# A change to a kernel

A Trainium2 kernel in raw Bass. Each change is traced through the code before it is run; then its result is given, and at the end why.

## The inputs

From the reference program:

~~~python
D_MODEL = 1024
BATCH = 1
SEQ = 256
DEPTH = 1
D_FF = 2816
HEAD_DIM = 64
NSA_HEADS = 8
NSA_KV_GROUPS = 2
NSA_HPG = NSA_HEADS // NSA_KV_GROUPS
CMP_BLOCK = 32
CMP_STRIDE = 16
CMP_HIDDEN = 256
SEL_BLOCK = 64
SEL_TOP_N = 16
SEL_Q_BLOCK = 64
WINDOW = 512
WIN_Q_BLOCK = 128
FOX_HEADS = 8
FOX_Q_BLOCK = 128
MEM_LEN = 256
MEM_HEADS = 4
MEM_HEAD_DIM = D_MODEL // MEM_HEADS
NUM_BUCKETS = 32
MAX_DISTANCE = 128
RMS_EPS = 1e-6
NEG_INF = -1e30
FORCE_BONUS = 1e4
NSA_Q = NSA_HEADS * HEAD_DIM
NSA_KV = NSA_KV_GROUPS * HEAD_DIM
FOX_W = FOX_HEADS * HEAD_DIM
IN_SPLITS = (NSA_Q, NSA_KV, NSA_KV, NSA_KV, NSA_KV, NSA_KV, NSA_KV, 3 * NSA_HEADS,
             FOX_W, FOX_W, FOX_W, FOX_HEADS, D_MODEL, D_MODEL)
IN_WIDTH = NSA_Q + 6 * NSA_KV + 3 * NSA_HEADS + 3 * FOX_W + FOX_HEADS + 2 * D_MODEL
DEPTH_2 = 2
N_A_LAYERS = DEPTH_2 // 2
N_B_LAYERS = DEPTH_2 - N_A_LAYERS
RWKV_HEADS = D_MODEL // HEAD_DIM
GN_EPS = 64e-5
N_Q_HEADS = D_MODEL // HEAD_DIM
N_KV_HEADS = 2
def setup_inputs(seed=0):
    out = dict(first_inputs(seed))
    for name, value in second_inputs(seed + 1).items():
        if name != "x":
            out[name + "_2"] = value
    return out
def setup_inputs(seed=0):
    import zlib
    import numpy as np
    out = dict(_drawn_inputs(seed))
    spreads = {}
    factors = {'ffn1_norm': 4.266,
     'mix_norm': 4.044,
     'cmp_pos_k': 4.257,
     'mem_q_norm': 8.0,
     'mem_kv_norm': 8.0,
     'ffn2_norm': 5.422,
     'ln_mix_2': 2.677,
     'a_w1_2': 8.0,
     'a_w2_2': 8.0,
     'a_gn_g_2': 5.337,
     'a_gn_b_2': 4.672,
     'kv_norm_2': 8.0,
     'k_gain_2': 8.0,
     'b_q_gain_2': 8.0,
     'b_sinks_2': 45.44}
    for name, (base, spread) in spreads.items():
        noise = np.random.default_rng([zlib.crc32(name.encode()), seed]).standard_normal(out[name].shape)
        drawn = base * np.exp(spread * noise) if base else spread * noise
        out[name] = __import__('jax').numpy.asarray(drawn.astype(out[name].dtype))
    for name, factor in factors.items():
        out[name] = (out[name] * factor).astype(out[name].dtype)
    return out
~~~

## The kernel

This version passes the check below. Parts that the changes do not touch are left out, as marked.

~~~python
from contextlib import ExitStack
import numpy as np
import concourse.bass as bass
from concourse import mybir
P = 128
SEQ = 256
TT = SEQ // P
D = 1024
KC = D // P
HD = 64
D_FF = 2816
D_FF2 = 4 * D
HEADS = 8
GROUPS = 2
HPG = HEADS // GROUPS
CMP_STRIDE, CMP_BLOCK = 16, 32
NCMP = SEQ // CMP_STRIDE - 1
# ... lines 18 to 20 left out
PAIRS = RH // 2
C = 32
NCH = SEQ // C
# ... lines 24 to 32 stand in the diff
ALU = mybir.AluOpType
ACT = mybir.ActivationFunctionType
AX = mybir.AxisListType.X
# ... lines 36 to 41 left out
FIRST = {}
# ... lines 43 to 46 left out
TILES = _at
RAW = [FIRST[name] + n for name, count in (("cmp", 4), ("lora", 2)) for n in range(count)]
CUT = [g for g in range(TILES) if g not in RAW]
# ... lines 50 to 62 left out
    out, at = {}, 0
# ... lines 64 to 72 left out
        self.handle, self.total, self.base = handle, 0, 0
    def one(self, n=1):
        self.total += n
        return self.handle, n
# ... lines 77 to 85 left out
class Chain:
    def __init__(self, eng, signal):
        self.eng, self.steps = eng, signal
    def done(self, ins):
        ins.then_inc(*self.steps.one())
        self.eng.wait_ge(self.steps.handle, self.steps.total)
def build(nc, a, out, stop=None):
    ctx = ExitStack()
    with ctx:
# ... lines 95 to 97 left out
        def sig(name):
            if name not in signals:
                signals[name] = Signal(ctx.enter_context(nc.semaphore(name)))
            return signals[name]
        def sb(stack, name, shape, dtype=F32):
            return stack.enter_context(nc.sbuf_tensor(name, shape, dtype))
        def pair(stack, name, shape):
            return tuple(sb(stack, f"{name}_{part}{nc.next_id()}", shape, F32R) for part in ("hi", "lo"))
        def stage():
            for s in signals.values():
                s.base = s.total
# ... lines 109 to 115 stand in the diff
        e.stat = sb(ctx, "stat", [P, 8])
        e.ps = ctx.enter_context(nc.psum_tensor("ps", [P, 8, 512], F32))
        e.loaded = [Signal(ctx.enter_context(nc.semaphore(f"tile_loaded{i}"))) for i in range(RING)]
        e.tile_hi = Signal(ctx.enter_context(nc.semaphore("tile_hi_ready")))
        e.tile_lo = Signal(ctx.enter_context(nc.semaphore("tile_lo_ready")))
        e.tile_done = Signal(ctx.enter_context(nc.semaphore("tile_done")))
        e.f_dram = nc.dram_tensor("f_dram", [8, 512], F32, kind="Internal").ap()
        e.n_dram = nc.dram_tensor("n_dram", [NCH, RH, C, C], F32, kind="Internal").ap()
        e.t_dram = nc.dram_tensor("t_dram", [NCH, RH, C, C], F32, kind="Internal").ap()
        stages = [
            ("load", lambda: load_stage(e)),
            ("ffn1", lambda: ffn_stage(e, "ffn1", "ffn1_norm", D_FF, True)),
            ("mixer", lambda: mixer_section(e, ctx, stop)),
# ... lines 129 to 147 left out
def place_in_cut(g):
    return g - sum(r < g for r in RAW)
def feed(e, sp, upto):
    last = min(TILES, upto + RING)
    while e.issued < last:
# ... lines 153 to 194 stand in the diff
def product(pe, out, left, right, start, stop):
    pe.matmul(out, left[0], right[0], start=start, stop=False)
    pe.matmul(out, left[0], right[1], start=False, stop=False)
    return pe.matmul(out, left[1], right[0], start=False, stop=stop)
def cut(pair, *index):
    return tuple(part[index] for part in pair)
ALL = slice(None)
# ... lines 202 to 228 stand in the diff
            xs = e.x[:, t, half * 512:(half + 1) * 512]
            if scale == 1.0:
                dve.tensor_tensor(xs, e.ps[:, bank0 + 2 * t + half, :], xs, ALU.add)
            else:
                dve.scalar_tensor_tensor(out=xs, in0=e.ps[:, bank0 + 2 * t + half, :], scalar=scale, in1=xs,
                                         op0=ALU.mult, op1=ALU.add)
def split_scaled(e, act, dve, factor, dst, tmp, whole=None):
    turned, scaled, headed = e.sig("x_turned"), e.sig("x_scaled"), e.sig("x_hi_ready")
    def place(n):
        t, half = n // 2, n % 2
        return ALL, slice(4 * half, 4 * half + 4), span(t, P)
    if act is not None:
        for n in range(4):
            act.wait_ge(*scaled.at(n + 1))
            act.activation(dst[0][place(n)], tmp[:, n], ACT.Copy).then_inc(*headed.one())
        return
    for n in range(5):
# ... lines 246 to 249 left out
        if n >= 1:
            dve.wait_ge(*headed.at(n))
            dve.tensor_tensor(dst[1][place(n - 1)], tmp[:, n - 1], dst[0][place(n - 1)].bitcast(F32), ALU.subtract)
def norm_stage(e, gain, src=None, dst=None, plain=False):
    e.stage()
    nc = e.nc
    src = e.x if src is None else src
# ... lines 257 to 260 left out
    with nc.Block() as block, ExitStack() as stack:
# ... lines 262 to 264 left out
        def _(act):
            for t in range(TT):
                act.activation(xn[:, t, :], src[:, t, :], ACT.Square,
# ... lines 268 to 274 stand in the diff
        def _(dve):
            link = Chain(dve, chain)
# ... lines 277 to 281 left out
            for t in range(TT):
                dve.tensor_scalar(xn[:, t, :], src[:, t, :], e.stat[:, 6 + t:7 + t], None,
                                  ALU.mult).then_inc(*normed.one())
            if plain:
                for n in range(4):
                    t, half = n // 2, n % 2
                    dve.wait_ge(*turned.at(n + 1))
                    dve.tensor_tensor(dst[:, 4 * half:4 * half + 4, span(t, P)],
# ... lines 290 to 296 stand in the diff
                t, half = n // 2, n % 2
                if half == 0:
                    pe.wait_ge(*normed.at(t + 1))
                for k in range(4):
                    tr = pe.transpose(e.ps[:, n, span(k, P)], xn[:, t, span(4 * half + k, P)], const(e, "ident"))
                tr.then_inc(*turned.one())
def ffn_stage(e, section, gain, width, gated):
    with ExitStack() as stack:
        hT = e.pair(stack, "hT", [P, KC, SEQ])
        norm_stage(e, gain, None, hT)
        ffn_products(e, section, hT, width, gated)
def ffn_products(e, section, hT, width, gated):
    e.stage()
    nc = e.nc
    steps = width // 256
    per = 3 if gated else 2
    g0 = FIRST[section]
    depth = 3
# ... lines 315 to 323 stand in the diff
        tmp = e.sb(stack, f"gate{nc.next_id()}", [P, 2, 2 * SEQ])
        def slot(part, j):
            at = 2 * (j % depth)
            return part[:, at:at + 2, :].rearrange("p m n -> p (m n)")
        @block.sync
        def _(sp):
            feed(e, sp, g0 + per * steps)
        @block.tensor
        def _(pe):
            def down(j):
                pe.wait_ge(*hidden_ready.at(j + 1))
                row_to_natural(e, pe, down_tile(j), hid, 2 * (j % depth), 4, j == 0, j == steps - 1)
            for j in range(steps):
                if j >= 2:
# ... lines 338 to 346 stand in the diff
                tile_after(e, act, up_tile(j, 0))
                if j >= 2:
# ... lines 349 to 351 left out
                heads_before(e, act, up_tile(j, per - 2) + 1)
                act.wait_ge(*whole_ready.at(j + 1))
# ... lines 354 to 361 stand in the diff
                if gated:
                    tile_after(e, dve, up_tile(j, 1))
                else:
# ... lines 365 to 371 stand in the diff
                dve.tensor_tensor(slot(hid[1], j), whole[:, j % 2, :], slot(hid[0], j).bitcast(F32),
# ... lines 373 to 380 stand in the diff
    nc = e.nc
    by = {"scalar": e.sig("act_evacuated"), "vector": e.sig("dve_evacuated")}
    counts, order = {"scalar": 0, "vector": 0}, []
    for job in jobs:
        counts[job[3]] += 1
        order.append(counts[job[3]])
    def evacuate_all(eng, kind):
# ... lines 388 to 394 stand in the diff
        def _(sp):
            feed(e, sp, jobs[-1][0] + 1)
        @block.tensor
        def _(pe):
            for n, (g, product, src, _, _) in enumerate(jobs):
                if n >= 8:
                    pe.wait_ge(*by[jobs[n - 8][3]].at(order[n - 8]))
                product(e, pe, g, src, n % 8)
# ... lines 403 to 408 left out
def out_stage(e, section, src):
    e.stage()
    g0 = FIRST[section]
# ... lines 412 to 482 left out
def attention_stage(e, units, fillers=(), hT=None, wide=False):
# ... lines 484 to 491 left out
    with nc.Block() as block, ExitStack() as stack:
# ... lines 493 to 540 left out
        def _(act):
            for step in range(n + 1):
# ... lines 543 to 551 left out
                if step < len(fillers):
                    g, dst = fillers[step]
                    tile_after(e, act, g)
                    act.activation(dst, e.ps[:, 7, :], ACT.Copy).then_inc(*filled.one())
                u = step - 1
                if u >= 0:
# ... lines 558 to 561 left out
                    src = e.ps[:, 4:6, :].rearrange("p b n -> p (b n)")[:, 0:width]
                    act.activation(pT[:, u % 2, 0:width], src, ACT.Copy).then_inc(*copied.one())
# ... lines 564 to 627 left out
        m.o_nsa = e.pair(stack, "o_nsa", [P, 4, SEQ])
        m.o_fox = e.pair(stack, "o_fox", [P, 4, SEQ])
# ... lines 630 to 648 left out
def bias_stage(e, m):
    e.stage()
    nc = e.nc
    loaded, stored, back, table_done, cmp_done, copied, flipped = (
        e.sig(x) for x in ("load0", "load1", "load2", "bias_row_ready", "cmp_bias_ready", "bias_row_copied",
                           "bias_flipped"))
    with nc.Block() as block, ExitStack() as stack:
# ... lines 656 to 661 left out
        def _(sp):
            sp.dma_start(buckets[:, :], e.a.buckets).then_inc(*loaded.one(16))
            sp.dma_start(table[:, :], e.a.table).then_inc(*loaded.one(16))
            sp.dma_start(flip[:, :], e.a.flip).then_inc(*loaded.one(16))
# ... lines 666 to 670 left out
        def _(pe):
            pe.wait_ge(*loaded.at(48))
# ... lines 673 to 695 left out
def mixer_projections(e, m):
    g = FIRST["mix"]
    flat = lambda v: v.rearrange("p m n -> p (m n)")
    def to_pairs(act, bank):
        for kind in range(2):
            for group in range(GROUPS):
                src = bank[group * HD:(group + 1) * HD, kind * SEQ:(kind + 1) * SEQ]
                act.activation(m.pairs_kv[kind][0:HD, group, :], src, ACT.Copy)
                last = act.activation(m.pairs_kv[kind][HD:P, group, 0:SEQ - 1], src[:, 1:SEQ], ACT.Copy)
# ... lines 705 to 772 left out
def compress_stage(e, m):
    e.stage()
    nc = e.nc
    g0 = FIRST["cmp"]
    NB = GROUPS * NCMP
# ... lines 778 to 781 left out
    with nc.Block() as block, ExitStack() as stack:
        blocks = [e.sb(stack, f"cmp_blocks{n}", [P, 16, GROUPS, NCMP]) for n in range(2)]
        hidden = [e.sb(stack, f"cmp_hidden{n}", [P, 2, NB]) for n in range(2)]
# ... lines 785 to 788 left out
        def _(sp):
            feed(e, sp, g0 + 4)
        @block.tensor
        def _(pe):
            for kind in range(2):
# ... lines 794 to 806 stand in the diff
                mm = pe.matmul(e.ps[0:HD, 4, 0:NB], w2k[:, mt, :], hidden[0][:, mt, :], start=(mt == 0), stop=(mt == 1))
            mm.then_inc(*kc_done.one())
            pe.wait_ge(*gelu_done.at(2))
            for g in range(GROUPS):
                for mt in range(2):
                    mm = pe.matmul(e.ps[0:NCMP, 5, g * HD:(g + 1) * HD], hidden[1][:, mt, g * NCMP:(g + 1) * NCMP],
                                   w2v[:, mt, :], start=(mt == 0), stop=(mt == 1))
# ... lines 814 to 829 left out
        def _(act):
            for kind in range(2):
                tile_after(e, act, g0 + 2 * kind + 1)
                act.activation(hidden[kind][:, :, :], e.ps[:, 2 * kind:2 * kind + 2, 0:NB],
                               ACT.Gelu_apprx_tanh).then_inc(*gelu_done.one())
            act.wait_ge(*sub_ready.at(1))
            act.activation(pc[:, :, :, :].rearrange("p t h c -> p (t h c)"),
                           pc[:, :, :, :].rearrange("p t h c -> p (t h c)"), ACT.Exp).then_inc(*exp_done.one())
            heads_before(e, act, g0 + 5)
        @block.vector
        def _(dve):
            link = Chain(dve, chain)
            for kind in range(2):
                pos = small(e, "pos_k" if kind == 0 else "pos_v")
                for half in range(2):
                    src = m.pairs_kv[kind][:, :, 16 * half:16 * half + 240].rearrange("p g (c s) -> p s g c", s=16)[:, 0:16:2]
                    x = dve.tensor_tensor(
                        blocks[kind][:, 8 * half:8 * half + 8], src,
# ... lines 848 to 851 left out
            dve.tensor_copy(kcT[HD:P, :], e.ps[0:HD, 4, NCMP:NB]).then_inc(*kc_copied.one())
# ... lines 853 to 865 left out
            dve.tensor_tensor(rows, rows, over(st[:, 0, :]), ALU.subtract).then_inc(*sub_ready.one())
# ... lines 867 to 873 left out
            link.done(x)
            dve.tensor_tensor(rows, rows, over(st[:, 3, :]), ALU.mult).then_inc(*weights_ready.one())
            dve.wait_ge(*turned.at(1))
            dve.tensor_copy(m.pcT[:, :, :].rearrange("p h n -> p (h n)"),
                            e.ps[0:NCMP, 0:4, :].rearrange("p b n -> p (b n)"))
            rests_before(e, dve, g0 + 5)
def nsa_unit(e, m, t, i):
    keys, cols = keys_of(t)
    def scores(pe, banks):
        for kind in range(2):
            for g in range(GROUPS):
                mm = pe.matmul(banks[g][:, kind, 0:keys], m.q[g * HD:(g + 1) * HD, i, t * P:(t + 1) * P],
                               m.ksw[g * HD:(g + 1) * HD, kind, 0:keys], start=True, stop=True)
# ... lines 887 to 892 left out
    def values(pe, pT, out):
        lasts = []
        for g in range(GROUPS):
            dst = out[g * HD:(g + 1) * HD, 0:P]
            for kind in range(2):
                for kb in range(t + 1):
                    at = kind * P + g * HD
                    pe.matmul(dst, m.vsw[:, kb, at:at + HD], pT[:, 2 * g + kind, kb, :],
                              start=(kind == 0 and kb == 0), stop=False)
            lasts.append(pe.matmul(dst, m.vc[:, g, :], m.pcT[:, g * HPG + i, t * P:(t + 1) * P],
# ... lines 903 to 908 left out
def fox_unit(e, m, t, j):
    keys, cols = keys_of(t)
    minus = const(e, "minus_head").rearrange("p (h n) -> p h n", h=HEADS)
    def scores(pe, banks):
        for cc in range(2):
            for par in range(2):
                pair = 2 * j + cc
# ... lines 916 to 940 left out
def up_stage(e, m):
    e.stage()
    nc = e.nc
    g0 = FIRST["up"]
    sig_done, y_done, headed, chain = (e.sig(x) for x in ("sigmoid_done", "y_done", "x_hi_ready", "dve_step"))
    flat = lambda v: v.rearrange("p m n -> p (m n)")
    with nc.Block() as block, ExitStack() as stack:
        part = e.sb(stack, "y_fox", [P, 2, 512])
        y = e.sb(stack, "y_whole", [P, 2, 512])
        @block.sync
        def _(sp):
            feed(e, sp, g0 + 4)
        @block.scalar
        def _(act):
            heads_before(e, act, g0 + 1)
# ... lines 956 to 959 left out
            for n in range(4):
                heads_before(e, act, g0 + n + 1)
                act.wait_ge(*y_done.at(n + 1))
                act.activation(flat(m.hT[0][:, 2 * n:2 * n + 2, :]), y[:, n % 2, :], ACT.Copy).then_inc(*headed.one())
        @block.tensor
        def _(pe):
# ... lines 966 to 978 stand in the diff
            def rest(n):
                dve.wait_ge(*headed.at(n + 1))
                dve.tensor_tensor(flat(m.hT[1][:, 2 * n:2 * n + 2, :]), y[:, n % 2, :],
                                  flat(m.hT[0][:, 2 * n:2 * n + 2, :]).bitcast(F32), ALU.subtract)
            for n in range(4):
                tile_after(e, dve, g0 + n)
# ... lines 985 to 988 left out
                link.done(dve.tensor_tensor(part[:, n % 2, :], e.ps[:, 2 * (n % 2) + 1, :],
                                            flat(m.ab[:, 8 + 2 * n:10 + 2 * n, :]), ALU.mult))
                dve.tensor_tensor(y[:, n % 2, :], y[:, n % 2, :], part[:, n % 2, :], ALU.add).then_inc(*y_done.one())
# ... lines 992 to 1012 left out
def load_mem_stage(e, mem):
    e.stage()
    loaded = e.sig("load0")
    with e.nc.Block() as block:
        @block.sync
        def _(sp):
            sp.dma_start(mem[:, :, :], e.a.mem.rearrange("(t p) d -> p t d", p=P)).then_inc(*loaded.one(16))
            sp.wait_ge(*loaded.at(16))
# ... lines 1021 to 1058 left out
        w.before, w.bT, w.kmT = big(stack, "before", "bT", "kmT")
# ... lines 1060 to 1076 left out
def rwkv_projections(e, w):
# ... lines 1078 to 1083 left out
    xs = [(w.gT, w.aT, w.ldT)[n % 3] for n in range(6)]
    first = [FIRST["r"], FIRST["k"], FIRST["v"]]
    g_lora = FIRST["lora"]
    flat = lambda v: v.rearrange("p m n -> p (m n)")
    with nc.Block() as block:
# ... lines 1089 to 1093 left out
        def _(dve):
            h, xx = w.h, w.xx
            def mix(n):
                for k in range(KC):
                    x = dve.scalar_tensor_tensor(out=xs[n][:, k, :], in0=xx[:, k, :], scalar=mu[:, n, k:k + 1],
                                                 in1=h[:, k, :], op0=ALU.mult, op1=ALU.add)
                x.then_inc(*xs_ready.one())
            def rest(n):
                dve.wait_ge(*headed.at(n + 1))
                dve.tensor_tensor(w.mixed[n % 2][1][:, :, :], xs[n][:, :, :],
                                  w.mixed[n % 2][0][:, :, :].bitcast(F32), ALU.subtract).then_inc(*split.one())
            dve.tensor_tensor(xx[:, :, 1:SEQ], h[:, :, 0:SEQ - 1], h[:, :, 1:SEQ], ALU.subtract)
# ... lines 1106 to 1109 left out
            for n in range(3):
                for i in range(4):
                    rests_before(e, dve, first[n] + i + 1)
                    if i == 0:
                        mix(n + 1)
                    if i == 2 and n < 2:
                        rest(n + 1)
            mix(4)
            mix(5)
            rests_before(e, dve, g_lora + 2)
            rests_before(e, dve, g_lora + 3)
        @block.tensor
        def _(pe):
            for n in range(3):
                pe.wait_ge(*split.at(n + 1))
                for i in range(4):
                    j = 4 * n + i
# ... lines 1127 to 1141 stand in the diff
            for k in range(KC):
# ... lines 1143 to 1151 stand in the diff
            for mt in range(KC):
                mm = pe.matmul(e.ps[:, mt // 2, (mt % 2) * SEQ:(mt % 2 + 1) * SEQ], l2[0:64, 0, mt * P:(mt + 1) * P],
                               w.hid[0:64, 0, :], start=True, stop=True)
            mm.then_inc(*lora_out.one())
            for mt in range(KC):
                mm = pe.matmul(e.ps[:, 4 + mt // 2, (mt % 2) * SEQ:(mt % 2 + 1) * SEQ], l2[64:P, 0, mt * P:(mt + 1) * P],
                               w.hid[64:P, 0, :], start=True, stop=True)
            mm.then_inc(*lora_out.one())
            pe.wait_ge(*lora_copied.at(1))
            for mt in range(KC):
# ... lines 1162 to 1174 stand in the diff
                for i in range(4):
# ... lines 1176 to 1182 stand in the diff
                    else:
                        x = act.activation(flat((w.rT, w.kT)[n][:, 2 * i:2 * i + 2, :]), bank, ACT.Copy)
                    x.then_inc(*evacuated.one())
            act.wait_ge(*lora_in.at(1))
            act.activation(w.hid[0:64, 0, :], e.ps[0:64, 4, 0:SEQ], ACT.Tanh).then_inc(*lora_hidden.one())
            act.wait_ge(*lora_in.at(2))
# ... lines 1189 to 1195 stand in the diff
                for mt in range(KC):
# ... lines 1197 to 1203 stand in the diff
            heads_before(e, act, g_lora + 3)
def rwkv_prepare(e, w):
    e.stage()
    nc = e.nc
    (cum_ready, prev_ready, exps, kk_ready, squared, sums_done, clamped, root, inv_ready, spread, rk_ready,
     bonus_done, chain) = (e.sig(x) for x in (
# ... lines 1210 to 1213 left out
    before, cum, ep, em = w.before, w.cum, w.ep, w.em
# ... lines 1215 to 1221 left out
    with nc.Block() as block, ExitStack() as stack:
        inv = e.sb(stack, "kk_inverse", [RH, 2, SEQ])
        @block.vector
        def _(dve):
# ... lines 1226 to 1242 left out
            dve.tensor_tensor(all2(before), all2(cum), all2(w.ldT), ALU.subtract).then_inc(*prev_ready.one())
# ... lines 1244 to 1259 left out
        def _(act):
# ... lines 1261 to 1268 left out
            act.activation(all2(before), all2(before), ACT.Exp).then_inc(*exps.one())
# ... lines 1270 to 1301 left out
def rwkv_grams(e, w):
# ... lines 1303 to 1309 left out
    with nc.Block() as block:
        @block.tensor
        def _(pe):
# ... lines 1313 to 1323 left out
            for n in range(8):
                src = (w.bT, w.kmT)[n // 4]
                t, half = (n % 4) // 2, n % 2
                pe.wait_ge(*read.at(n + 1))
                bank = 4 + n if n < 4 else n - 4
# ... lines 1329 to 1355 left out
def rwkv_inverse(e, w):
    e.stage()
    v = rwkv_views(w)
    loaded, solved, stored, back, chain = (e.sig(x) for x in ("load0", "inverse_ready", "load1", "load2", "dve_step"))
    with e.nc.Block() as block:
        @block.sync
        def _(sp):
            sp.dma_start(v.n.rearrange("p j i -> p (j i)"), e.n_dram.rearrange("c h j i -> (c h) (j i)")).then_inc(*loaded.one(16))
# ... lines 1364 to 1372 left out
        def _(dve):
# ... lines 1374 to 1377 left out
            dve.wait_ge(*loaded.at(16))
# ... lines 1379 to 1386 left out
def rwkv_chunks(e, w):
# ... lines 1388 to 1390 left out
    z_ready, z_done, chain, loaded = (e.sig(x) for x in ("state_ready", "state_done", "dve_step", "load0"))
# ... lines 1392 to 1400 left out
    def copy_out(eng, copy, par, ch):
        b, rows = place(ch)
        eng.wait_ge(*w_done[par].at(ch + 1))
        copy(rhs[rows, par, :], e.ps[rows, par, :]).then_inc(*w_copied[par].one())
        eng.wait_ge(*u_done[par].at(ch + 1))
        if ch >= 1:
            eng.wait_ge(*y_done[par].at(ch))
        copy(u[rows, par, :], e.ps[rows, 2 + par, :]).then_inc(*u_copied[par].one())
    def copy_y(eng, copy, par, ch):
        eng.wait_ge(*y_done[par].at(ch + 1))
        copy(y[:, ch // 4, par], e.ps[:, 6 + par, :].rearrange("p (a d) -> p a d", d=HD)).then_inc(*y_copied[par].one())
    with e.nc.Block() as block, ExitStack() as stack:
        zsum = e.sb(stack, "state_sum", [P, PAIRS, HD])
        @block.sync
        def _(sp):
            lo, hi = ROWS_AT["gn_g"][0], ROWS_AT["gn_b"][1]
            sp.dma_start(w.before[:, :, :].rearrange("p m n -> p (m n)"), e.a.rows[:, lo:hi]).then_inc(*loaded.one(16))
            sp.wait_ge(*loaded.at(16))
# ... lines 1419 to 1482 left out
def rwkv_group_norm(e, w, dst):
# ... lines 1484 to 1492 left out
    with e.nc.Block() as block, ExitStack() as stack:
# ... lines 1494 to 1498 left out
        def _(dve):
# ... lines 1500 to 1503 left out
            dve.tensor_tensor(y, y, over(1), ALU.subtract).then_inc(*centred.one())
# ... lines 1505 to 1534 left out
def swa_section(e, stop):
    nc = e.nc
    with ExitStack() as stack:
# ... lines 1538 to 1541 left out
        s.o, kvT, hT = (e.pair(stack, name, [P, KC, SEQ]) for name in ("o_swa", "kvT", "hT"))
        norm_stage(e, "kv_norm", None, kvT)
        norm_stage(e, "ln_mix1", None, hT)
        swa_projections(e, s, kvT, hT)
        attention_stage(e, [swa_unit(e, s, t, j) for t in range(TT) for j in range(4)])
        out_stage(e, "wo2", s.o)
def swa_projections(e, s, kvT, hT):
    e.stage()
    g_kv, g_q = FIRST["kv"], FIRST["wq"]
# ... lines 1551 to 1556 left out
    with e.nc.Block() as block, ExitStack() as stack:
# ... lines 1558 to 1560 left out
        def _(sp):
            sp.dma_start(s.sinks[:, :], e.a.rows[:, slice(*ROWS_AT["sinks"])]).then_inc(*sinks_loaded.one(16))
            feed(e, sp, g_q + 4)
# ... lines 1564 to 1575 stand in the diff
                col_to_T(e, pe, g_q + n, hT, 1 + n)
            pe.wait_ge(*squared.at(1))
            pe.matmul(e.ps[0:RH, 7, 0:SEQ], head_sum[:, 0, :], sq[:, PAIRS, :], start=True, stop=True)
            for pair in range(PAIRS):
                if pair % 2 == 0:
                    pe.wait_ge(*squared.at(pair // 2 + 2))
                mm = pe.matmul(e.ps[0:RH, 6, 0:SEQ], head_sum[:, pair, :], sq[:, pair, :], start=(pair == 0), stop=(pair == PAIRS - 1))
# ... lines 1583 to 1585 left out
            for n in range(PAIRS + 1):
                which = 1 if n == PAIRS else 0
                mm = pe.matmul(e.ps[:, n // 2, n % 2 * SEQ:(n % 2 + 1) * SEQ], head_back[0:RH, n % PAIRS, :],
                               inv[:, 2, which, :], start=True, stop=True)
# ... lines 1590 to 1592 left out
        def _(act):
            tile_after(e, act, g_kv)
            act.activation(s.q[:, PAIRS, :], e.ps[:, 0, 0:SEQ], ACT.Copy).then_inc(*raw.one())
            act.activation(sq[:, PAIRS, :], e.ps[:, 0, 0:SEQ], ACT.Square).then_inc(*squared.one())
            act.activation(s.v[:, :, :], e.ps[:, 5, 0:SEQ].rearrange("p (t n) -> p t n", t=TT), ACT.Copy).then_inc(*raw.one())
            for n in range(4):
                tile_after(e, act, g_q + n)
                act.activation(flat(s.q[:, 2 * n:2 * n + 2, :]), e.ps[:, 1 + n, :], ACT.Copy).then_inc(*raw.one())
# ... lines 1601 to 1622 left out
def swa_unit(e, s, t, j):
# ... lines 1624 to 1638 left out
    def values(pe, pT, out):
        lasts = []
        for g in range(2):
# ... lines 1642 to 1645 left out
            lasts.append(mm)
        return lasts
    def store(link, out):
        return store_pair(link, cut(s.o, ALL, span(j, 2), span(t, P)), out.rearrange("p (c n) -> p c n", c=2))
    sink = s.sinks[:, :].rearrange("p (g c) -> p g c", g=2)[:, :, 2 * j:2 * j + 2]
# ... lines 1651 to 1657 stand in the diff
def column(v):
    return np.asarray(v).reshape(-1, P).T
# ... lines 1660 to 1664 left out
    half = n_heads // 2
    return np.concatenate([np.arange(h * HD, (h + 1) * HD) for i in range(half) for h in (i, i + half)])
def lay_out_stream(i):
    tiles = []
    def ffn(ups, down):
# ... lines 1670 to 1678 stand in the diff
    w_in = i["mix_w_in"][0]
    at, start = {}, 0
# ... lines 1681 to 1683 left out
        at[name] = np.arange(start, start + width)
# ... lines 1685 to 1688 left out
        for half in range(2):
# ... lines 1690 to 1692 left out
    tiles.extend(row_tiles(i["mix_w_out"][0]))
    cols(i["mem_w_kv"][0])
    cols(i["mem_w_q"][0])
    tiles.extend(row_tiles(i["mem_w_o"][0]))
# ... lines 1697 to 1736 left out
    for pair in range(PAIRS):
        for half in range(2):
# ... lines 1739 to 1786 left out
~~~

## The check

Each version is built for the chip and then run in the instruction-level simulator with its race detector on. The run must end, and the outputs must be finite and agree with the reference within bounds. A version can fail by a data race, a semaphore race, a deadlock, NaN or inf, wrong values, a read of memory that it has not written, or a refusal by the build. The simulator fills memory that was never written with NaN and refuses most reads of bytes that still belong to an earlier tile.

## Change 1, to the kernel above

~~~diff
--- before.py
+++ after.py
@@ -24,9 +24,11 @@
 RMS_EPS = 1e-6
 GN_EPS = 64e-5
 NEG = -1e30
+LAG = 2
 RING = 4
-SPLIT = 2
+SPLIT = 4
 TILE = 2048
+HALF = TILE // 2
 WIN = 128
 F32 = mybir.dt.float32
 F32R = mybir.dt.float32r
@@ -109,7 +111,7 @@
         e.sig, e.sb, e.stage, e.pair = sig, sb, stage, pair
         e.ring = sb(ctx, "ring", [P, RING, TILE])
         e.x = sb(ctx, "x_sb", [P, TT, D])
-        e.w_hi, e.w_lo = pair(ctx, "tile", [P, SPLIT, TILE])
+        e.w_hi, e.w_lo = pair(ctx, "tile", [P, SPLIT, HALF])
         e.hi_issued = e.lo_issued = 0
         e.const = sb(ctx, "const_sb", [P, CONST_N])
         e.small = sb(ctx, "small_sb", [P, SMALL_N])
@@ -153,42 +155,55 @@
         g = e.issued
         former = g - RING
         if former in RAW:
-            sp.wait_ge(e.tile_done.handle, former + 1)
+            multiplied(e, sp, former)
         elif former >= 0:
-            sp.wait_ge(e.tile_lo.handle, place_in_cut(former) + 1)
+            sp.wait_ge(e.tile_lo.handle, 2 * place_in_cut(former) + 2)
         sp.dma_start(e.ring[:, g % RING, :], e.a.stream[g]).then_inc(e.loaded[g % RING].handle, 16)
         e.issued += 1
-def may_split(n, g):
-    return n < len(CUT) and (n < SPLIT or CUT[n - SPLIT] <= g - 2) and (
-        CUT[n] - RING not in RAW or CUT[n] - RING <= g - 2)
+def multiplied(e, eng, g, half=1):
+    eng.wait_ge(e.tile_done.handle, 2 * g + half + 1)
+def may_split(n, done):
+    if n >= 2 * len(CUT):
+        return False
+    tile, before = CUT[n // 2], n - SPLIT
+    return (before < 0 or 2 * CUT[before // 2] + before % 2 < done) and (
+        tile - RING not in RAW or 2 * (tile - RING) + 1 < done)
 def heads_before(e, act, g):
-    while may_split(e.hi_issued, g):
+    heads_after(e, act, 2 * g - 1)
+def rests_before(e, dve, g):
+    rests_after(e, dve, 2 * g - 1)
+def heads_after(e, act, done):
+    while may_split(e.hi_issued, done):
         n = e.hi_issued
-        tile = CUT[n]
-        act.wait_ge(e.loaded[tile % RING].handle, 16 * (tile // RING + 1))
-        if n >= SPLIT:
-            act.wait_ge(e.tile_done.handle, CUT[n - SPLIT] + 1)
-        act.activation(e.w_hi[:, n % SPLIT, :], e.ring[:, tile % RING, :], ACT.Copy).then_inc(e.tile_hi.handle, 1)
+        tile, before = CUT[n // 2], n - SPLIT
+        if n % 2 == 0:
+            act.wait_ge(e.loaded[tile % RING].handle, 16 * (tile // RING + 1))
+        if before >= 0:
+            multiplied(e, act, CUT[before // 2], before % 2)
+        act.activation(e.w_hi[:, n % SPLIT, :], e.ring[:, tile % RING, span(n % 2, HALF)],
+                       ACT.Copy).then_inc(e.tile_hi.handle, 1)
         e.hi_issued += 1
-def rests_before(e, dve, g):
-    while may_split(e.lo_issued, g):
+def rests_after(e, dve, done):
+    while may_split(e.lo_issued, done):
         n = e.lo_issued
         dve.wait_ge(e.tile_hi.handle, n + 1)
-        dve.tensor_tensor(e.w_lo[:, n % SPLIT, :], e.ring[:, CUT[n] % RING, :], e.w_hi[:, n % SPLIT, :].bitcast(F32),
-                          ALU.subtract).then_inc(e.tile_lo.handle, 1)
+        dve.tensor_tensor(e.w_lo[:, n % SPLIT, :], e.ring[:, CUT[n // 2] % RING, span(n % 2, HALF)],
+                          e.w_hi[:, n % SPLIT, :].bitcast(F32), ALU.subtract).then_inc(e.tile_lo.handle, 1)
         e.lo_issued += 1
 def split_before(e, eng, g):
     (heads_before if eng is e.nc.scalar else rests_before)(e, eng, g)
 def tile_after(e, eng, g):
     split_before(e, eng, g + 1)
-    eng.wait_ge(e.tile_done.handle, g + 1)
-def arrived(e, pe, g, **dims):
-    n = place_in_cut(g)
+    multiplied(e, eng, g)
+def arrived(e, pe, g, half):
+    n = 2 * place_in_cut(g) + half
     pe.wait_ge(e.tile_lo.handle, n + 1)
-    return tuple(w[:, n % SPLIT, :].rearrange("p (k n) -> p k n", **dims) for w in (e.w_hi, e.w_lo))
-def arrived_raw(e, pe, g, k):
+    return e.w_hi[:, n % SPLIT, :], e.w_lo[:, n % SPLIT, :]
+def chunks_of(pair):
+    return tuple(part.rearrange("p (k n) -> p k n", k=KC) for part in pair)
+def arrived_raw(e, pe, g):
     pe.wait_ge(e.loaded[g % RING].handle, 16 * (g // RING + 1))
-    return e.ring[:, g % RING, :].rearrange("p (k n) -> p k n", k=k)
+    return e.ring[:, g % RING, :]
 def store_pair(link, dst, src):
     link.done(link.eng.tensor_copy(dst[0], src))
     return link.eng.tensor_tensor(dst[1], src, dst[0].bitcast(F32), ALU.subtract)
@@ -202,27 +217,29 @@
 def span(n, width):
     return slice(n * width, (n + 1) * width)
 def col_to_T(e, pe, g, src, bank):
-    w = arrived(e, pe, g, k=KC)
     for m in range(2):
+        w = chunks_of(arrived(e, pe, g, m))
         for k in range(KC):
-            mm = product(pe, e.ps[:, bank, span(m, SEQ)], cut(w, ALL, k, span(m, P)), cut(src, ALL, k, ALL),
+            mm = product(pe, e.ps[:, bank, span(m, SEQ)], cut(w, ALL, k, ALL), cut(src, ALL, k, ALL),
                          k == 0, k == KC - 1)
-    mm.then_inc(*e.tile_done.one())
+        mm.then_inc(*e.tile_done.one())
 def col_to_natural(e, pe, g, src, bank):
-    w = arrived(e, pe, g, k=KC)
+    arrived(e, pe, g, 1)
+    n = 2 * place_in_cut(g) % SPLIT
+    w = tuple(part[:, n:n + 2, :].rearrange("p m (k n) -> p m k n", k=KC) for part in (e.w_hi, e.w_lo))
     for t in range(TT):
         for k in range(KC):
-            mm = product(pe, e.ps[:, bank, span(t, 256)], cut(src, ALL, k, span(t, P)), cut(w, ALL, k, ALL),
-                         k == 0, k == KC - 1)
-    mm.then_inc(*e.tile_done.one())
+            mm = product(pe, e.ps[:, bank, span(t, 256)].rearrange("p (m n) -> p m n", m=2),
+                         cut(src, ALL, k, span(t, P)), cut(w, ALL, ALL, k, ALL), k == 0, k == KC - 1)
+    mm.then_inc(*e.tile_done.one(2))
 def row_to_natural(e, pe, g, src, k0, bank0, first, last):
-    w = arrived(e, pe, g, k=2)
     for k in range(2):
+        w = arrived(e, pe, g, k)
         for t in range(TT):
             for half in range(2):
                 mm = product(pe, e.ps[:, bank0 + 2 * t + half, :], cut(src, ALL, k0 + k, span(t, P)),
-                             cut(w, ALL, k, span(half, 512)), first and k == 0, last and k == 1)
-    mm.then_inc(*e.tile_done.one())
+                             cut(w, ALL, span(half, 512)), first and k == 0, last and k == 1)
+        mm.then_inc(*e.tile_done.one())
 def add_residual(e, dve, bank0, scale):
     for t in range(TT):
         for half in range(2):
@@ -268,7 +285,7 @@
                                accum_out=e.stat[:, t:t + 1]).then_inc(*squares.one())
             act.wait_ge(*mean.at(1))
             act.activation(e.stat[:, 4:6], e.stat[:, 2:4], ACT.Sqrt).then_inc(*root.one())
-            heads_before(e, act, e.tile_done.total + 1)
+            heads_after(e, act, e.tile_done.total)
             if not plain:
                 split_scaled(e, act, None, factor, dst, tmp)
         @block.vector
@@ -290,7 +307,7 @@
                                       e.ps[:, n, :].rearrange("p (k n) -> p k n", k=4), factor(half, t), ALU.mult)
             else:
                 split_scaled(e, None, dve, factor, dst, tmp)
-            rests_before(e, dve, e.tile_done.total + 1)
+            rests_after(e, dve, e.tile_done.total)
         @block.tensor
         def _(pe):
             for n in range(4):
@@ -315,9 +332,9 @@
     act_done, whole_ready, hi_ready, hidden_ready = (
         e.sig(x) for x in ("gate_ready", "hidden_whole_ready", "hidden_hi_ready", "hidden_ready"))
     def up_tile(j, which):
-        return g0 + (0 if j == 0 else per - 1 + per * (j - 1)) + which
+        return g0 + (per - 1) * j + max(j - LAG, 0) + which
     def down_tile(j):
-        return g0 + (per * steps - 1 if j == steps - 1 else (per - 1) * 2 + per * j)
+        return g0 + (per - 1) * min(j + LAG + 1, steps) + j
     with nc.Block() as block, ExitStack() as stack:
         hid = e.pair(stack, "hidden", [P, depth * 2, SEQ])
         whole = e.sb(stack, f"hidden_whole{nc.next_id()}", [P, 2, 2 * SEQ])
@@ -338,9 +355,10 @@
                     pe.wait_ge(*hidden_ready.at(j - 1))
                 for which in range(per - 1):
                     col_to_T(e, pe, up_tile(j, which), hT, 2 * (j % 2) + which)
-                if j >= 1:
-                    down(j - 1)
-            down(steps - 1)
+                if j >= LAG:
+                    down(j - LAG)
+            for j in range(steps - LAG, steps):
+                down(j)
         @block.scalar
         def _(act):
             for j in range(steps):
@@ -354,8 +372,8 @@
                 act.activation(slot(hid[0], j), whole[:, j % 2, :], ACT.Copy).then_inc(*hi_ready.one())
                 if j + 1 < steps:
                     heads_before(e, act, up_tile(j + 1, 0))
-            heads_before(e, act, down_tile(steps - 1))
-            heads_before(e, act, down_tile(steps - 1) + 1)
+            for j in range(steps - LAG, steps):
+                heads_before(e, act, down_tile(j) + 1)
         @block.vector
         def _(dve):
             for j in range(steps):
@@ -365,7 +383,7 @@
                     rests_before(e, dve, up_tile(j, 0) + 1)
                 dve.wait_ge(*act_done.at(j + 1))
                 if j >= depth:
-                    dve.wait_ge(e.tile_done.handle, down_tile(j - depth) + 1)
+                    multiplied(e, dve, down_tile(j - depth))
                 dve.tensor_tensor(whole[:, j % 2, :], e.ps[:, 2 * (j % 2) + 1, :] if gated else tmp[:, j % 2, :],
                                   tmp[:, j % 2, :], ALU.mult).then_inc(*whole_ready.one())
                 dve.wait_ge(*hi_ready.at(j + 1))
@@ -373,8 +391,8 @@
                                   ALU.subtract).then_inc(*hidden_ready.one())
                 if j + 1 < steps:
                     rests_before(e, dve, up_tile(j + 1, 0))
-            rests_before(e, dve, down_tile(steps - 1))
-            tile_after(e, dve, down_tile(steps - 1))
+            for j in range(steps - LAG, steps):
+                tile_after(e, dve, down_tile(j))
             add_residual(e, dve, 4, 0.5 if gated else 1.0)
 def project_stage(e, jobs, extra=None):
     e.stage()
@@ -388,7 +406,7 @@
         for n, (g, _, _, who, evacuate) in enumerate(jobs):
             split_before(e, eng, g + 1)
             if who == kind:
-                eng.wait_ge(e.tile_done.handle, g + 1)
+                multiplied(e, eng, g)
                 evacuate(eng, e.ps[:, n % 8, :]).then_inc(*by[kind].one())
     with nc.Block() as block:
         @block.sync
@@ -794,13 +812,13 @@
                 pe.wait_ge(*blocks_ready.at(kind + 1))
                 for half in range(2):
                     g = g0 + 2 * kind + half
-                    w = arrived_raw(e, pe, g, KC)
+                    w = arrived_raw(e, pe, g).rearrange("p (m k n) -> p m k n", m=2, k=KC)
                     for mt in range(2):
                         for k in range(KC):
-                            mm = pe.matmul(e.ps[:, 2 * kind + mt, 0:NB], w[:, k, mt * P:(mt + 1) * P],
+                            mm = pe.matmul(e.ps[:, 2 * kind + mt, 0:NB], w[:, mt, k, :],
                                            blocks[kind][:, 8 * half + k].rearrange("p g c -> p (g c)"),
                                            start=(half == 0 and k == 0), stop=(half == 1 and k == KC - 1))
-                    mm.then_inc(*e.tile_done.one())
+                    mm.then_inc(*e.tile_done.one(2))
             pe.wait_ge(*gelu_done.at(1))
             w2k, w2v = (small(e, f"cmp_{x}_w2").rearrange("p (k n) -> p k n", k=2) for x in "kv")
             for mt in range(2):
@@ -966,13 +984,13 @@
             for n in range(4):
                 if n >= 2:
                     pe.wait_ge(*y_done.at(n - 1))
-                w = arrived(e, pe, g0 + n, k=KC)
-                for which, src in enumerate((m.o_nsa, m.o_fox)):
-                    for mt in range(2):
+                for mt in range(2):
+                    w = chunks_of(arrived(e, pe, g0 + n, mt))
+                    for which, src in enumerate((m.o_nsa, m.o_fox)):
                         for k in range(4):
                             mm = product(pe, e.ps[:, 2 * (n % 2) + which, span(mt, SEQ)],
-                                         cut(w, ALL, 4 * which + k, span(mt, P)), cut(src, ALL, k, ALL), k == 0, k == 3)
-                mm.then_inc(*e.tile_done.one())
+                                         cut(w, ALL, 4 * which + k, ALL), cut(src, ALL, k, ALL), k == 0, k == 3)
+                    mm.then_inc(*e.tile_done.one())
         @block.vector
         def _(dve):
             link = Chain(dve, chain)
@@ -1127,15 +1145,15 @@
                     if j >= 8:
                         pe.wait_ge(*evacuated.at(j - 7))
                     (col_to_natural if n == 2 else col_to_T)(e, pe, first[n] + i, w.mixed[n % 2], j % 8)
-            l1 = arrived_raw(e, pe, g_lora, KC)
+            l1 = arrived_raw(e, pe, g_lora).rearrange("p (m k n) -> p m k n", m=2, k=KC)
             pe.wait_ge(*evacuated.at(8))
             pe.wait_ge(*xs_ready.at(4))
             for k in range(KC):
-                mm = pe.matmul(e.ps[0:64, 4, 0:SEQ], l1[:, k, 0:64], xs[3][:, k, :], start=(k == 0), stop=(k == KC - 1))
+                mm = pe.matmul(e.ps[0:64, 4, 0:SEQ], l1[:, 0, k, 0:64], xs[3][:, k, :], start=(k == 0), stop=(k == KC - 1))
             mm.then_inc(*lora_in.one())
             pe.wait_ge(*xs_ready.at(5))
             for k in range(KC):
-                mm = pe.matmul(e.ps[64:P, 5, 0:SEQ], l1[:, k, 64:P], xs[4][:, k, :], start=(k == 0), stop=(k == KC - 1))
+                mm = pe.matmul(e.ps[64:P, 5, 0:SEQ], l1[:, 0, k, 64:P], xs[4][:, k, :], start=(k == 0), stop=(k == KC - 1))
             mm.then_inc(*lora_in.one())
             pe.wait_ge(*xs_ready.at(6))
             tail = small(e, "g1_tail").rearrange("p (k n) -> p k n", k=KC)
@@ -1143,9 +1161,9 @@
                 mm = pe.matmul(e.ps[0:32, 7, 0:SEQ], tail[:, k, :], xs[5][:, k, :], start=(k == 0), stop=(k == KC - 1))
             mm.then_inc(*lora_in.one())
             for k in range(KC):
-                mm = pe.matmul(e.ps[:, 6, 0:SEQ], l1[:, k, P:2 * P], xs[5][:, k, :], start=(k == 0), stop=(k == KC - 1))
-            mm.then_inc(*e.tile_done.one())
-            l2 = arrived_raw(e, pe, g_lora + 1, 2)
+                mm = pe.matmul(e.ps[:, 6, 0:SEQ], l1[:, 1, k, :], xs[5][:, k, :], start=(k == 0), stop=(k == KC - 1))
+            mm.then_inc(*e.tile_done.one(2))
+            l2 = arrived_raw(e, pe, g_lora + 1).rearrange("p (k n) -> p k n", k=2)
             pe.wait_ge(*evacuated.at(12))
             pe.wait_ge(*lora_hidden.at(4))
             pe.wait_ge(*tail_loaded.at(16))
@@ -1162,13 +1180,13 @@
                 dst = e.ps[:, mt // 2, (mt % 2) * SEQ:(mt % 2 + 1) * SEQ]
                 pe.matmul(dst, w.g2_tail[:, mt * P:(mt + 1) * P], w.hid[0:32, 2, :], start=True, stop=False)
                 mm = pe.matmul(dst, l2[:, 1, mt * P:(mt + 1) * P], w.hid[:, 1, :], start=False, stop=True)
-            mm.then_inc(*e.tile_done.one())
+            mm.then_inc(*e.tile_done.one(2))
         @block.scalar
         def _(act):
             def head(n):
                 act.wait_ge(*xs_ready.at(n + 1))
                 if n == 2:
-                    act.wait_ge(e.tile_done.handle, first[0] + 4)
+                    multiplied(e, act, first[0] + 3)
                 act.activation(w.mixed[n % 2][0][:, :, :], xs[n][:, :, :], ACT.Copy).then_inc(*headed.one())
             head(0)
             for n in range(3):
@@ -1176,7 +1194,7 @@
                     heads_before(e, act, first[n] + i + 1)
                     if i == 1 and n < 2:
                         head(n + 1)
-                    act.wait_ge(e.tile_done.handle, first[n] + i + 1)
+                    multiplied(e, act, first[n] + i)
                     bank = e.ps[:, (4 * n + i) % 8, :]
                     if n == 2:
                         x = act.activation(w.v[:, :, i * 256:(i + 1) * 256], bank.rearrange("p (t n) -> p t n", t=TT), ACT.Copy)
@@ -1189,7 +1207,7 @@
             act.activation(w.hid[64:P, 0, :], e.ps[64:P, 5, 0:SEQ], ACT.Copy).then_inc(*lora_hidden.one())
             act.wait_ge(*lora_in.at(3))
             act.activation(w.hid[0:32, 2, :], e.ps[0:32, 7, 0:SEQ], ACT.Sigmoid).then_inc(*lora_hidden.one())
-            act.wait_ge(e.tile_done.handle, g_lora + 1)
+            multiplied(e, act, g_lora)
             act.activation(w.hid[:, 1, :], e.ps[:, 6, 0:SEQ], ACT.Sigmoid).then_inc(*lora_hidden.one())
             for n, (dst, bias) in enumerate(((w.ldT, "w0"), (w.aT, "a0"))):
                 act.wait_ge(*lora_out.at(n + 1))
@@ -1197,7 +1215,7 @@
                     x = act.activation(dst[:, mt, :], e.ps[:, 4 * n + mt // 2, (mt % 2) * SEQ:(mt % 2 + 1) * SEQ],
                                        ACT.Sigmoid, bias=small(e, bias)[:, mt:mt + 1])
                 x.then_inc(*lora_copied.one())
-            act.wait_ge(e.tile_done.handle, g_lora + 2)
+            multiplied(e, act, g_lora + 1)
             for b in range(4):
                 act.activation(flat(w.gT[:, 2 * b:2 * b + 2, :]), e.ps[:, b, :], ACT.Copy)
             heads_before(e, act, g_lora + 2)
@@ -1564,12 +1582,14 @@
             sp.wait_ge(*sinks_loaded.at(16))
         @block.tensor
         def _(pe):
-            w = arrived(e, pe, g_kv, k=KC)
+            w = chunks_of(arrived(e, pe, g_kv, 0))
             for k in range(KC):
-                product(pe, e.ps[:, 0, 0:SEQ], cut(w, ALL, k, span(0, P)), cut(kvT, ALL, k, ALL), k == 0, k == KC - 1)
+                mm = product(pe, e.ps[:, 0, 0:SEQ], cut(w, ALL, k, ALL), cut(kvT, ALL, k, ALL), k == 0, k == KC - 1)
+            mm.then_inc(*e.tile_done.one())
+            w = chunks_of(arrived(e, pe, g_kv, 1))
             for t in range(TT):
                 for k in range(KC):
-                    mm = product(pe, e.ps[:, 5, span(t, P)], cut(kvT, ALL, k, span(t, P)), cut(w, ALL, k, span(1, P)),
+                    mm = product(pe, e.ps[:, 5, span(t, P)], cut(kvT, ALL, k, span(t, P)), cut(w, ALL, k, ALL),
                                  k == 0, k == KC - 1)
             mm.then_inc(*e.tile_done.one())
             for n in range(4):
@@ -1651,7 +1671,7 @@
     return Unit(keys=keys, scores=scores, combine=combine, values=values, store=store, sink=sink, gate=None)
 def col_tiles(w, columns):
     for at in range(0, len(columns), 256):
-        yield w[:, columns[at:at + 256]].reshape(KC, P, 256).transpose(1, 0, 2).reshape(P, TILE)
+        yield w[:, columns[at:at + 256]].reshape(KC, P, 2, P).transpose(1, 2, 0, 3).reshape(P, TILE)
 def row_tiles(w):
     for at in range(0, w.shape[0], 256):
         yield w[at:at + 256].reshape(2, P, D).transpose(1, 0, 2).reshape(P, TILE)
@@ -1670,9 +1690,9 @@
         ups, downs = [list(col_tiles(w, np.arange(w.shape[1]))) for w in ups], list(row_tiles(down))
         for j in range(len(downs)):
             tiles.extend(u[j] for u in ups)
-            if j:
-                tiles.append(downs[j - 1])
-        tiles.append(downs[-1])
+            if j >= LAG:
+                tiles.append(downs[j - LAG])
+        tiles.extend(downs[-LAG:])
     def cols(w, columns=None):
         tiles.extend(col_tiles(w, np.arange(w.shape[1]) if columns is None else columns))
     ffn([i["ffn1_w_gate"][0], i["ffn1_w_up"][0]], i["ffn1_w_down"][0])
~~~

### Trace

1. The hunks, in order.
- Constants: `LAG = 2`, `SPLIT` 2 to 4, `HALF = TILE // 2`.
- `e.w_hi, e.w_lo`: four half-tile slots where there were two whole ones.
- `feed`, `may_split`, `heads_*`, `rests_*`, `arrived`: `tile_done`, `tile_hi` and `tile_lo` now count halves; bounds become `2 * g - 1`.
- `col_to_T`, `col_to_natural`, `row_to_natural`: operand views and two increments per tile.
- `norm_stage`: `heads_after/rests_after(tile_done.total)`.
- FFN: `up_tile`, `down_tile`, PE order, final loops.
- `project_stage`: `multiplied`.
- compress: raw view `w[:, mt, k, :]`, `one(2)`; its split calls are not altered.
- up, rwkv, swa: half views, `multiplied`.
- `col_tiles`, `ffn` layout on the host.

2. Space. Each of `w_hi` and `w_lo` was 2 × 2048 × 4 = 16 KiB per partition and is now 4 × 1024 × 4 = 16 KiB. No growth.

3. Layout. `reshape(KC, P, 2, P).transpose(1, 2, 0, 3)` gives partition, m, k, n. Half m of a column tile is then (k n), 8 × 128 = 1024, which is what `chunks_of` reads. The raw cmp view "p (m k n)" and lora's `l1[:, 0, k, 0:64]`, `[:, 0, k, 64:P]`, `[:, 1, k, :]` name the old columns 0–63, 64–127 and 128–255. A row tile keeps (k n) with k of 2, so half k is 1024 columns, and `span(half, 512)` fits it. All agree.

4. `col_to_natural`: n is `2 * place % 4`, so 0 or 2, and `n:n + 2` stays inside the four slots. The moving view is [P, 2, 128] against an output [P, 2, 128] in one bank, 256 fp32. `arrived(e, pe, g, 1)` waits for the later half, and `tile_lo` counts halves in order, so both are in. Closed.

5. Slot reuse. Head n writes slot n % 4 after `multiplied(e, act, CUT[before // 2], before % 2)` with before = n - 4, the last reader of that slot. The rest waits `tile_hi` n + 1, so it inherits that wait. The ring load waits `tile_lo` ≥ 2·place + 2, both halves. Every multiply adds 2 per tile: two single increments, or `one(2)` in `col_to_natural`, compress and lora. The Trainium skill gives compute semaphores an increment of 1; whether an increment of 2 is refused is not stated for this builder. No finding is built on it.

6. FFN indices, gated, steps 11, per 3. `up_tile(2, 0)` = 4, `up_tile(3, 0)` = 6 + 1 = 7, `down_tile(0)` = 2·3 + 0 = 6. The host emits u0 u0 u1 u1 u2 u2 d0 u3 u3 d1, so d0 is at 6. The last two: `down_tile(9)` = 22 + 9 = 31, `down_tile(10)` = 32. Agrees with `downs[-LAG:]`.

7. FFN buffers. Can hidden slot j % 3 be overwritten early? At j = 3 the vector engine runs `multiplied(e, dve, down_tile(0))` before `whole`, and the head waits `whole_ready`. The PE issues down(0) before ups 3, so the wait is met. Closed.

8. FFN waits. The new bound is stricter: `heads_before(g)` goes to `2 * g - 1`, so it may wait for half index 2g - 2, the first half of tile g - 1. The old rule stopped at tile g - 2. At the end of trip j ≥ 2, `heads_before(e, act, up_tile(j + 1, 0))` therefore waits for the first half of down(j - 2). That needs `hidden_ready.at(j - 1)`, from an earlier trip, and splits whose `before` is the tile two earlier, already in the bound of trip j. Met. At the end, `heads_before(down_tile(9) + 1)` = tile 32 waits up to the first half of tile 31, which this stage multiplies. Closed.

9. `norm_stage`: `heads_after(e, act, e.tile_done.total)` admits only half indices below the total, all completed in earlier stages. In `project_stage`, `split_before(e, eng, g + 1)` waits for the first half of job g, which the PE multiplies in that stage; job n needs only the evacuation of job n - 8. Closed.

10. Compress. Its own tiles are g0 to g0 + 3, all RAW. Does the unaltered `heads_before(e, act, g0 + 5)` stay inside the stage? The bound is done = 2(g0 + 5) - 1 = 2g0 + 9. With place p for tile g0 - 1, the cut list goes on p + 1 = g0 + 4, p + 2 = g0 + 5, p + 3 = g0 + 6.

11. Trips on the scalar engine. Kind 0: `tile_after(g0 + 1)` gives done = 2g0 + 3. Tile g0 + 4 has before = g0 - 2 and RAW predecessor g0 with 2g0 + 1 < 2g0 + 3, so its halves are admitted. Tile g0 + 5 needs 2g0 + 3 < 2g0 + 3, refused. Kind 1: done = 2g0 + 7 admits g0 + 5. Tile g0 + 6 half 0 has n = 2(p + 3), before = 2(p + 1), which is tile g0 + 4 half 0, index 2g0 + 8; refused.

12. Final call, done = 2g0 + 9. For g0 + 6 half 0: 2g0 + 8 < 2g0 + 9 holds, and `2 * (tile - RING) + 1` = 2g0 + 5 < 2g0 + 9 holds. So the engine emits `multiplied(e, act, g0 + 4, 0)`, a wait for `tile_done` ≥ 2g0 + 9. The old test, `CUT[n - SPLIT] <= g - 2`, was g0 + 4 <= g0 + 3, false, so no such wait existed.

13. Who can raise it? The printed PE loop multiplies four tiles, each `one(2)`, leaving `tile_done` at 2(g0 + 4) = 2g0 + 8. `feed(e, sp, g0 + 4)` marks g0 + 4 as the following stage's first tile. Some PE lines after the value products are left out; the old bound, which stopped at g0 + 3, matches no further tile there.

14. Could the PE reach g0 + 4 in the next stage while the scalar engine waits? `norm_stage` opens with `act.activation(xn[:, t, :], src[:, t, :], ACT.Square` on `e.x`, which `add_residual` writes on the vector engine at the end of the previous block, and no printed line waits between them. The Trainium skill's architecture page says engines synchronize only through semaphores, so the block's end has to join the engines. The scalar engine then never reaches that join, and the PE never leaves the stage. The vector engine is caught too: `rests_before(e, dve, g0 + 5)` waits for the `tile_hi` of that same half.

15. The same slip in `rwkv_projections`: `heads_before(e, act, g_lora + 3)` has done = 2·g_lora + 5. Tile g_lora + 4 has before = tile g_lora + 2 half 0, index 2·g_lora + 4, admitted, though the stage ends at tile g_lora + 1. That comes later in the run.

16. up and swa: the halves are taken in order, each with its increment. In up, `heads_before(g0 + n + 1)` waits at most for the first half of tile g0 + n, which the stage multiplies. Groups in one bank use disjoint columns, one after another. Closed.

17. Weighing. Views, slots, FFN order and counts hold. The certain fault, on every schedule, is the wait in compress for 2g0 + 9 when the stage can only bring 2g0 + 8; lora repeats it later. The forecast is a hang in the mixer's compress stage, before any output exists.

Verdict before the run: it deadlocks (chance of passing: 4 in 100).

### Result

The version deadlocked.

~~~text
DeadlockException: Deadlock detected!
simulate(): machine quiescent with 7 timeline(s) still parked — deadlock:
  Core 0: PL waits for ACT, ACT waits for PE, PE waits for PL.
  Core 0: PL is stuck at I-3229 (EventSemaphore): barrier_Pool_Activation_PE_DVE_SP_gather (Sem96) is 2 and must be >= 4. ACT I-3220 (Drain, just before kernel.py:565) would add 1, but comes 2 instructions after I-3174, where ACT is stuck; 121 more instructions would add to it.
  Core 0: ACT is stuck at I-3174 (Activation, kernel.py:183): tile_done (Sem106) is 96 and must be >= 97. PE I-3281 (Matmult, kernel.py:213) would add 1, but comes 29 instructions after I-3223, where PE is stuck; 301 more instructions would add to it.
  Core 0: PE is stuck at I-3223 (EventSemaphore, just before kernel.py:903): barrier_Pool_Activation_PE_DVE_SP_release (Sem97) is 0 and must be >= 1. PL I-3230 (EventSemaphore) would add 4, but comes 1 instruction after I-3229, where PL is stuck; 30 more instructions would add to it.
  Core 0: SP is stuck at I-3227 (EventSemaphore, just before kernel.py:161): barrier_Pool_Activation_PE_DVE_SP_release (Sem97) is 0 and must be >= 1. PL I-3230 (EventSemaphore) would add 4, but comes 1 instruction after I-3229, where PL is stuck; 30 more instructions would add to it.
  Core 0: DVE is stuck at I-3215 (TensorTensor, kernel.py:190): tile_hi_ready (Sem104) is 92 and must be >= 93. ACT I-3174 (Activation, kernel.py:183) would add 1, but ACT is stuck at it; 303 more instructions would add to it.
~~~

## Why change 1 failed

Another version passed the same check. Against the failing version:

~~~diff
--- before.py
+++ after.py
@@ -853,7 +853,7 @@
             act.wait_ge(*sub_ready.at(1))
             act.activation(pc[:, :, :, :].rearrange("p t h c -> p (t h c)"),
                            pc[:, :, :, :].rearrange("p t h c -> p (t h c)"), ACT.Exp).then_inc(*exp_done.one())
-            heads_before(e, act, g0 + 5)
+            heads_after(e, act, 2 * (g0 + 4))
         @block.vector
         def _(dve):
             link = Chain(dve, chain)
@@ -894,7 +894,7 @@
             dve.wait_ge(*turned.at(1))
             dve.tensor_copy(m.pcT[:, :, :].rearrange("p h n -> p (h n)"),
                             e.ps[0:NCMP, 0:4, :].rearrange("p b n -> p (b n)"))
-            rests_before(e, dve, g0 + 5)
+            rests_after(e, dve, 2 * (g0 + 4))
 def nsa_unit(e, m, t, i):
     keys, cols = keys_of(t)
     def scores(pe, banks):
@@ -1135,7 +1135,7 @@
             mix(4)
             mix(5)
             rests_before(e, dve, g_lora + 2)
-            rests_before(e, dve, g_lora + 3)
+            rests_after(e, dve, 2 * (g_lora + 2))
         @block.tensor
         def _(pe):
             for n in range(3):
@@ -1219,7 +1219,7 @@
             for b in range(4):
                 act.activation(flat(w.gT[:, 2 * b:2 * b + 2, :]), e.ps[:, b, :], ACT.Copy)
             heads_before(e, act, g_lora + 2)
-            heads_before(e, act, g_lora + 3)
+            heads_after(e, act, 2 * (g_lora + 2))
 def rwkv_prepare(e, w):
     e.stage()
     nc = e.nc
~~~

`heads_before` now calls `heads_after(e, act, 2 * g - 1)`. For `heads_before(e, act, g0 + 5)` the bound is 2·g0 + 9, so the half index 2·g0 + 8, the first half of tile g0 + 4, counts as done. The passing code's `CUT[n - SPLIT] <= g - 2` tested g0 + 4 <= g0 + 3 and refused it.

The head of tile g0 + 6 is therefore issued and must wait for `tile_done` 2·g0 + 9. Compress leaves 2·g0 + 8. The message's 96 and 97 fit g0 = 44; `tile_hi` 92 is then head index 92, half 0 of tile 50, whose slot's former half is that of tile 48.

ACT parks on `tile_done` and DVE on `tile_hi` 93. PE and SP have reached the block's barrier, so its count is 2 of 4. The PE's next `tile_done` increment lies beyond the release, which closes the cycle.

Hunks 1 and 2 set the bound to 2·(g0 + 4) = 2·g0 + 8, so the half is refused: a cure. Hunks 3 and 4 do the same for lora, a stage not reached here.

The rule, from the code and message, is that a stage may wait only for halves it multiplies itself or that earlier stages did. A chip would hang too (not run): the Trainium skill names an unsatisfiable set of semaphore waits as a cause of hangs.

The trace in hindsight. The forecast was right. Step 12 decided it: 2g0 + 8 < 2g0 + 9 admits the half, giving the wait for 2g0 + 9 that the message shows as 97.

Step 9 is false where it says "job n needs only the evacuation of job n - 8": `arrived` also makes the PE wait for `tile_lo`. Its conclusion stands: the passing version keeps those calls unchanged. Step 8 is false where it calls the new bound stricter: the bound is looser, since it also admits the first half of tile g - 1, and that is what the unaltered call in compress met.

Steps 13 and 14 rested on left-out PE lines and an inferred join at the block's end; the message confirms both, with `tile_done` stopped at 96 and PE and SP held at the block's barrier. Step 5's doubt over `one(2)` is settled for build and simulator: the kernel built and counted to 96.

Step 15's second fault is real by the same arithmetic, 2·g_lora + 4 < 2·g_lora + 5; the passing version lacks it, through `2 * (g_lora + 2)`.

To carry over. When a semaphore count is split from whole tiles into halves, recompute each look-ahead bound at a stage's last call, and check that the largest index it admits is multiplied in that stage or earlier.
